# A change to a kernel

A Trainium2 kernel in raw Bass for eight cores. Each change is traced through the code before it is run; then its result is given, and at the end why.

## The inputs

From the reference program:

~~~python
D_MODEL = 1024
BATCH = 1
SEQ = 512
DEPTH = 2
N_MIXERS = 2
N_LAYERS_A = (DEPTH + N_MIXERS - 1) // N_MIXERS
N_LAYERS_B = DEPTH // N_MIXERS
D_FF = 2816
FFN_RESIDUAL_SCALE = 0.5
N_SUBLAYER_NORMS = 6
SGU_DIM = 2 * D_MODEL
SGU_GROUPS = 8
SGU_GROUP_DIM = SGU_DIM // SGU_GROUPS
CHUNK = 128
CONV_DIM = D_MODEL
CONV_WIDTH = 31
EPS = 1e-6
kernel_name = "hybrid_sgu_conformer_conv_macaron"
_drawn_inputs = setup_inputs
def setup_inputs(seed: int = 0) -> dict:
    key = jax.random.key(seed)
    ks = jax.random.split(key, 18)
    f32 = jnp.float32
    nrm = lambda k, shape, scale: (jax.random.normal(k, shape, f32) * scale).astype(f32)
    x = jax.random.normal(ks[0], (BATCH, SEQ, D_MODEL), f32)
    norm_g = 1.0 + nrm(ks[1], (DEPTH, N_SUBLAYER_NORMS, D_MODEL), 0.05)
    ff_w_gate = nrm(ks[2], (DEPTH, 2, D_MODEL, D_FF), D_MODEL ** -0.5)
    ff_w_up = nrm(ks[3], (DEPTH, 2, D_MODEL, D_FF), D_MODEL ** -0.5)
    ff_w_down = nrm(ks[4], (DEPTH, 2, D_FF, D_MODEL), D_FF ** -0.5)
    sgu_w_in = nrm(ks[5], (N_LAYERS_A, D_MODEL, 2 * SGU_DIM), D_MODEL ** -0.5)
    sgu_ln_g = 1.0 + nrm(ks[6], (N_LAYERS_A, SGU_DIM), 0.05)
    sgu_ln_b = nrm(ks[7], (N_LAYERS_A, SGU_DIM), 0.02)
    sgu_w_spatial = nrm(ks[8], (N_LAYERS_A, SGU_GROUPS, CHUNK, CHUNK), CHUNK ** -0.5)
    sgu_b_spatial = 1.0 + nrm(ks[9], (N_LAYERS_A, SGU_GROUPS, CHUNK), 0.1)
    sgu_w_out = nrm(ks[10], (N_LAYERS_A, SGU_DIM, D_MODEL), SGU_DIM ** -0.5)
    conv_w_pw1 = nrm(ks[11], (N_LAYERS_B, D_MODEL, 2 * CONV_DIM), D_MODEL ** -0.5)
    conv_w_dw = nrm(ks[12], (N_LAYERS_B, CONV_WIDTH, CONV_DIM), CONV_WIDTH ** -0.5)
    conv_b_dw = nrm(ks[13], (N_LAYERS_B, CONV_DIM), 0.02)
    conv_ln_g = 1.0 + nrm(ks[14], (N_LAYERS_B, CONV_DIM), 0.05)
    conv_ln_b = nrm(ks[15], (N_LAYERS_B, CONV_DIM), 0.02)
    conv_w_pw2 = nrm(ks[16], (N_LAYERS_B, CONV_DIM, D_MODEL), CONV_DIM ** -0.5)
    return {
        "x": x, "norm_g": norm_g,
        "ff_w_gate": ff_w_gate, "ff_w_up": ff_w_up, "ff_w_down": ff_w_down,
        "sgu_w_in": sgu_w_in, "sgu_ln_g": sgu_ln_g, "sgu_ln_b": sgu_ln_b,
        "sgu_w_spatial": sgu_w_spatial, "sgu_b_spatial": sgu_b_spatial, "sgu_w_out": sgu_w_out,
        "conv_w_pw1": conv_w_pw1, "conv_w_dw": conv_w_dw, "conv_b_dw": conv_b_dw,
        "conv_ln_g": conv_ln_g, "conv_ln_b": conv_ln_b, "conv_w_pw2": conv_w_pw2,
    }
def setup_inputs(seed=0):
    import zlib
    import numpy as np
    out = dict(_drawn_inputs(seed))
    spreads = {}
    factors = {'sgu_ln_b': 6.467, 'conv_ln_b': 5.229}
    for name, (base, spread) in spreads.items():
        noise = np.random.default_rng([zlib.crc32(name.encode()), seed]).standard_normal(out[name].shape)
        drawn = base * np.exp(spread * noise) if base else spread * noise
        out[name] = __import__('jax').numpy.asarray(drawn.astype(out[name].dtype))
    for name, factor in factors.items():
        out[name] = (out[name] * factor).astype(out[name].dtype)
    return out
~~~

## The kernel

This version passes the check below. Parts that the changes do not touch are left out, as marked.

~~~python
from contextlib import ExitStack
import numpy as np
import concourse.bass as bass
from concourse import mybir
F32 = mybir.dt.float32
ACT = mybir.ActivationFunctionType
ALU = mybir.AluOpType
P = 128
CORES = 8
SEQ = 512
D_MODEL = 1024
KT = D_MODEL // P
D_FF = 2816
FT = D_FF // P
SGU_DIM = 2 * D_MODEL
ST = SGU_DIM // P
GROUPS = 8
GD = SGU_DIM // GROUPS
CHUNK = 128
TAPS = 31
EPS = 1e-6
N_NORMS = 12
OWN = SEQ // CORES
BEFORE = 32
MID = BEFORE + OWN
SLOTS = 192
BAND = 32
STRIPS = P // BAND
ALL, M, L = (0, 1, 2, 3, 4, 5), (0, 1, 2), (1, 2)
WIDE = 512
SLABS = 4
PIECE = SLABS * WIDE
HALF = WIDE // 2
Y_WIDE = D_MODEL // STRIPS
FFN_STEPS, SGU_STEPS, CONV_STEPS = 2 * D_FF // WIDE, 2 * SGU_DIM // WIDE, 2 * D_MODEL // WIDE
FFN_SUPERS = ((0, 1, 2, 3), (4, 5, 6, 7), (8, 9, 10))
KIND, SUPERS, OUT_BANDS, OUT_CHUNKS, PRE, POST = range(6)
SUBS = [("ffn", [(n, ALL) for n in FFN_SUPERS], ALL, (3, 4, 4), 0, 1),
        ("sgu", [((0, 1, 2, 3), ALL), ((4, 5, 6, 7), M)], M, (4, 4), 2, 3),
        ("ffn", [(n, M) for n in FFN_SUPERS], M, (3, 4, 4), 4, 5),
        ("ffn", [(n, M) for n in FFN_SUPERS], M, (3, 4, 4), 6, 7),
        ("conv", [((0, 1, 2, 3), M)], L, (4,), 8, 9),
        ("ffn", [(n, L) for n in FFN_SUPERS], L, (4, 3, 2, 1, 1), 10, 11)]
LAST = len(SUBS) - 1
N_IN = [sum(len(steps) for steps, _ in sub[SUPERS]) for sub in SUBS]
N_OUT = [sum(sub[OUT_CHUNKS]) for sub in SUBS]
FIRST_ROW = [sum(2 * N_IN[p] + N_OUT[p] for p in range(q)) for q in range(len(SUBS))]
PIECES = []
for q, sub in enumerate(SUBS):
    PIECES += [("in", q, s, half) for steps, _ in sub[SUPERS] for half in range(2) for s in steps]
    PIECES += [("out", q, j) for j in range(N_OUT[q])]
PLACE = {piece: n for n, piece in enumerate(PIECES)}
FIRST_SLABS = PIECES[:8]
RING = 14
SGU_TABLES_AFTER = 18
def weight_row(piece):
    if piece[0] == "in":
        _, q, s, half = piece
        return FIRST_ROW[q] + 2 * s + half
    _, q, j = piece
    return FIRST_ROW[q] + 2 * N_IN[q] + j
BASE = {("in", 0, 0): 0, ("in", 0, 1): 0, ("in", 0, 2): 0, ("out", 0): 0,
        ("in", 1, 0): 0, ("in", 1, 1): 0, ("mix", 1): 3, ("out", 1): 0,
        ("in", 2, 0): 3, ("in", 2, 1): 0, ("in", 2, 2): 3, ("out", 2): 0,
        ("in", 3, 0): 3, ("in", 3, 1): 0, ("in", 3, 2): 3, ("out", 3): 0,
        ("in", 4, 0): 3, ("out", 4): 0,
        ("in", 5, 0): 2, ("in", 5, 1): 4, ("in", 5, 2): 0, ("out", 5): 2}
def bands_of(phase):
    if phase[0] == "in":
        return SUBS[phase[1]][SUPERS][phase[2]][1]
    return M if phase[0] == "mix" else SUBS[phase[1]][OUT_BANDS]
def bank_of(phase, band):
    return BASE[phase] + bands_of(phase).index(band)
STAYS = [(phase, band) for phase in BASE for band in bands_of(phase)]
def stay_before(phase, band):
    n = STAYS.index((phase, band))
    same = [stay for stay in STAYS[:n] if bank_of(*stay) == bank_of(phase, band)]
    return same[-1] if same else None
def pairs(bands):
    return [bands[n:n + 2] for n in range(0, len(bands), 2)]
def turns():
    found = []
    for q, sub in enumerate(SUBS):
        found.append(("stat", q))
        if sub[KIND] == "ffn":
            found += [("turn", q, n, pair) for n, (_, bands) in enumerate(sub[SUPERS]) for pair in pairs(bands)]
        elif sub[KIND] == "sgu":
            found += [("moment", 0), ("moment", 1)] + [("turn", q, 1, (band,)) for band in M]
        else:
            found += [("turn", q, 0, pair) for pair in pairs(M)] + [("taps",), ("channels", 0), ("channels", 1)]
    return found
TURNS = turns()
TURN_BANKS = (6, 7)
REACH = {0: (0, 1, 2), 1: (1, 2), 2: (2,), 3: (0, 1, 2), 4: (0,), 5: (0,)}
REACH_AT = {b: sum(len(REACH[c]) for c in range(b)) for b in REACH}
N_REACH = sum(len(r) for r in REACH.values())
DVE_TAPS, ACT_TAPS, OWN_TAPS = range(0, 14), range(14, 22), range(22, TAPS)
TAP_SLOTS = 4
CONV_AT = BEFORE - (TAPS - 1)
def sum_order():
    order, dve, act = [], list(DVE_TAPS), list(ACT_TAPS)
    while dve or act:
        order += [dve.pop(0)] if dve else []
        if act and (len(order) % 3 == 2 or not dve):
            order.append(act.pop(0))
    return order
SUM_ORDER = sum_order()
O_NORM = 0
O_DW_B = O_NORM + N_NORMS * KT
O_CLN_G = O_DW_B + KT
O_CLN_B = O_CLN_G + KT
O_DW = O_CLN_B + KT
N_PARAM = O_DW + KT * TAPS
class Signal:
    def __init__(self, sem, events):
        self.sem, self.events = sem, list(events)
        self.count = {e: i + 1 for i, e in enumerate(self.events)}
        self.raised = 0
    def at(self, event):
        return self.sem, self.count[event]
    def now(self, event):
        assert self.events[self.raised] == event, (self.events[self.raised], event)
        self.raised += 1
        return self.sem
def build_trunk(nc, x_in, params, spatial, causal, sgu_gain_shift, sgu_bias, weights, out):
    with ExitStack() as ctx:
        cursor = [-(-nc.sbuf_base // 64) * 64]
        def region(nbytes):
            at = cursor[0]
            cursor[0] += -(-nbytes // 64) * 64
            return at
        def sb(name, shape, at=None):
            n = 4 * int(np.prod(shape[1:]))
            return nc.alloc_sbuf_tensor_at(name, shape, F32, offset=region(n) if at is None else at)
        x_fm = sb("x_fm", [P, KT, SLOTS])
        xs = sb("xs", [P, KT, SLOTS])
        sq = sb("sq", [P, KT, SLOTS])
        add_x = sb("add_x", [P, KT, BAND])
        mid_at = region(4 * max(FT * SLOTS, (6 + 3 + 3) * WIDE + ST * MID, KT * (MID + 3 * OWN) + 2 * TAP_SLOTS * KT * OWN + 3 * OWN))
        h_fm = sb("h_fm", [P, FT, SLOTS], at=mid_at)
        v = sb("v", [P, 6, WIDE], at=mid_at)
        u = sb("u", [P, 3, WIDE], at=mid_at + 4 * 6 * WIDE)
        gated = sb("gated", [P, 3, WIDE], at=mid_at + 4 * 9 * WIDE)
        g_fm = sb("g_fm", [P, ST, MID], at=mid_at + 4 * 12 * WIDE)
        conv_in = sb("conv_in", [P, KT, MID], at=mid_at)
        conv_y = sb("conv_y", [P, KT, OWN], at=mid_at + 4 * KT * MID)
        conv_sq = sb("conv_sq", [P, KT, OWN], at=mid_at + 4 * KT * (MID + OWN))
        z_fm = sb("z_fm", [P, KT, OWN], at=mid_at + 4 * KT * (MID + 2 * OWN))
        taps_at = mid_at + 4 * KT * (MID + 3 * OWN)
        tap_dve = sb("tap_dve", [P, TAP_SLOTS, KT, OWN], at=taps_at)
        tap_act = sb("tap_act", [P, TAP_SLOTS, KT, OWN], at=taps_at + 4 * TAP_SLOTS * KT * OWN)
        ln_at = taps_at + 8 * TAP_SLOTS * KT * OWN
        ln_root = sb("ln_root", [P, OWN], at=ln_at)
        ln_inv = sb("ln_inv", [P, OWN], at=ln_at + 4 * OWN)
        tap_own = sb("tap_own", [P, 2, KT, OWN])
        gate = sb("gate", [P, 2, HALF])
        h = sb("h", [P, 6, HALF])
        y = sb("y", [P, 6, Y_WIDE])
        w_spatial = sb("w_spatial", [P, 6, 2, MID])
        w_causal = sb("w_causal", [P, 6, MID])
        w_mix = sb("w_mix", [P, STRIPS, 2, N_REACH, BAND])
        sgu_gain = sb("sgu_gain", [P, WIDE])
        sgu_shift = sb("sgu_shift", [P, WIDE])
        s_bias = sb("s_bias", [P, 3, 2])
        w_raw = [sb(f"w_raw{slot}", [P, PIECE]) for slot in range(RING)]
        ident = sb("ident", [P, P])
        ones = sb("ones", [P, P])
        same_token = sb("same_token", [P, BAND])
        par = sb("par", [P, N_PARAM])
        eps = sb("eps", [P, 1])
        four_eps = sb("four_eps", [P, 1])
        pre_root = sb("pre_root", [P, 6])
        pre_inv = sb("pre_inv", [P, 6])
        y_stats = sb("y_stats", [P, 6, 6])
        y_mv = sb("y_mv", [P, 6, 2])
        y_ms = sb("y_ms", [P, 6])
        post_root = sb("post_root", [P, 6])
        post_inv = sb("post_inv", [P, 6])
        v_stats = sb("v_stats", [P, 6, 6])
        v_mv = sb("v_mv", [P, 6, 2])
        v_mean = sb("v_mean", [P, 6])
        v_off = sb("v_off", [P, 6])
        v_root = sb("v_root", [P, 6])
        v_inv = sb("v_inv", [P, 6])
        assert cursor[0] <= nc.sbuf_usable_end, (cursor[0], nc.sbuf_usable_end)
        bank = [ctx.enter_context(nc.psum_tensor(f"bank{i}", [P, WIDE], F32)) for i in range(8)]
        gains = par[:, O_NORM:O_DW_B].rearrange("p (n k) -> p n k", k=KT)
        dw_b = par[:, O_DW_B:O_CLN_G].rearrange("p (k o) -> p k o", o=1)
        cln_g, cln_b = par[:, O_CLN_G:O_CLN_B], par[:, O_CLN_B:O_DW]
        dw = par[:, O_DW:N_PARAM].rearrange("p (k j) -> p k j", j=TAPS)
        def col(c):
            return slice(c, c + 1)
        def strip(g):
            return slice(BAND * g, BAND * (g + 1))
        def tokens(band, n=1):
            return slice(BAND * band, BAND * (band + n))
        def gain_row(row):
            return gains[:, row, :].rearrange("p (k o) -> p k o", o=1).broadcast_to([P, KT, BAND])
        def sums(phase, band):
            return bank[bank_of(phase, band)]
        def turn_bank(use):
            return bank[TURN_BANKS[TURNS.index(use) % 2]]
        def square_root_column(phase, band):
            return sums(phase, band)[:, Y_WIDE:Y_WIDE + 1]
        def turned_y(phase, band):
            return sums(phase, band)[:, Y_WIDE:2 * Y_WIDE]
        def out_operand(q, kt, band):
            if q == 1:
                return g_fm[:, kt, tokens(band)]
            if q == 4:
                return z_fm[:, kt, tokens(band - 1)]
            return h_fm[:, kt, tokens(band)]
        def sem(name):
            return ctx.enter_context(nc.semaphore(name))
        is_kind = lambda q, kind: SUBS[q][KIND] == kind
        in_phases = [("in", q, n) for q, sub in enumerate(SUBS) for n in range(len(sub[SUPERS]))]
        in_bands = [(phase, band) for phase in in_phases for band in bands_of(phase)]
        out_bands = [(q, band) for q, sub in enumerate(SUBS) for band in sub[OUT_BANDS]]
        slab_loaded = [sem(f"slab_loaded{n}") for n in range(2 * SLABS)]
        raw_loaded = [sem(f"raw_loaded{slot}") for slot in range(RING)]
        x_loaded = [sem(f"x_loaded{i}") for i in range(2)]
        par_loaded, sgu_loaded, out_stored = sem("par_loaded"), sem("sgu_loaded"), sem("out_stored")
        const_ready = Signal(sem("const_ready"), ["eps", "four_eps", "ones", "zero", "ident", "w_mix"])
        masked = Signal(sem("masked"), [(g, b) for g in range(STRIPS) for b in REACH])
        squared = Signal(sem("squared"), [(0, w) for w in (0, 1, "four", "two", "one")]
                         + [(q, band, w) for q in range(1, len(SUBS)) for band in SUBS[q - 1][OUT_BANDS]
                            for w in ("eight", "four", "two", "one")])
        xs_first = Signal(sem("xs_first"), range(KT))
        func_done = Signal(sem("func_done"), in_bands)
# ... lines 230 to 256 left out
        def raw(piece):
            return w_raw[PLACE[piece] % RING]
        def loaded(piece):
            n = PLACE[piece]
            return raw_loaded[n % RING], 16 * (n // RING + (n % RING >= len(FIRST_SLABS)))
        def complete(phase, band):
            if phase[0] == "mix":
                return mixed.at(band)
            if band != bands_of(phase)[-1]:
                return filled.at((phase, band))
            if phase[0] == "out":
                return used.at(("out", phase[1], N_OUT[phase[1]] - 1))
            return used.at(("in", phase[1], SUBS[phase[1]][SUPERS][phase[2]][0][-1], 1))
        def emptied(phase, band):
            if phase[0] == "mix":
                return mix_gated.at(band)
            if phase[0] == "out":
                return x_step.at((phase[1], band, "gain"))
            return func_done.at((phase, band)) if is_kind(phase[1], "sgu") else made.at((phase, band))
        def turn_emptied(use):
            if use[0] == "stat":
                return rooted.at(("pre", use[1]))
            if use[0] == "moment":
                return rooted.at(("v",)) if use[1] else v_step.at("mean")
            if use[0] == "taps":
                return conv_dve.at("sum")
            if use[0] == "channels":
                return conv_dve.at("centred") if use[1] == 0 else rooted.at(("conv",))
            return turn_copied.at(use)
        block = ctx.enter_context(nc.Block())
        @block.sync
        def _(sp):
            for n in range(2):
                tiles = slice(n * SLABS, (n + 1) * SLABS)
                sp.dma_start(x_fm[:, tiles, :], x_in[:, tiles, :]).then_inc(x_loaded[n], 16)
            for half in range(2):
                for j in range(SLABS):
                    at = slice(j * WIDE, (j + 1) * WIDE)
                    for s in SUBS[0][SUPERS][0][0]:
                        piece = ("in", 0, s, half)
                        sp.dma_start(raw(piece)[:, at], weights[weight_row(piece)][:, at]).then_inc(slab_loaded[SLABS * half + j], 16)
            for n in range(len(FIRST_SLABS), len(PIECES)):
                if n >= RING:
                    sp.wait_ge(*used.at(PIECES[n - RING]))
                sp.dma_start(w_raw[n % RING][:], weights[weight_row(PIECES[n])]).then_inc(raw_loaded[n % RING], 16)
                if n == SGU_TABLES_AFTER:
                    for g in range(STRIPS):
                        for b in ALL:
                            rows, half = strip(b % STRIPS), b // STRIPS
                            sp.dma_start(w_spatial[strip(g), b], spatial[rows, half, 2 * g:2 * g + 2]).then_inc(sgu_loaded, 16)
                            sp.dma_start(w_causal[strip(g), b], causal[rows, half]).then_inc(sgu_loaded, 16)
                        for b in M:
                            sp.dma_start(s_bias[strip(g), b], sgu_bias[strip(b), 2 * g:2 * g + 2]).then_inc(sgu_loaded, 16)
                        columns = slice(g * WIDE, (g + 1) * WIDE)
                        sp.dma_start(sgu_gain[strip(g)], sgu_gain_shift[0, columns].partition_broadcast(BAND)).then_inc(sgu_loaded, 16)
                        sp.dma_start(sgu_shift[strip(g)], sgu_gain_shift[1, columns].partition_broadcast(BAND)).then_inc(sgu_loaded, 16)
            for band in L:
                sp.wait_ge(*x_step.at((LAST, band, "x")))
                sp.dma_start(out[:, :, tokens(band - 1)], x_fm[:, :, tokens(band)]).then_inc(out_stored, 16)
            sp.wait_ge(out_stored, 16 * len(L))
        SGU_DMAS = STRIPS * (2 * len(ALL) + len(M) + 2)
        @block.gpsimd
        def _(pool):
            pool.memset(eps[:], EPS).then_inc(const_ready.now("eps"), 1)
            pool.memset(four_eps[:], 4 * EPS).then_inc(const_ready.now("four_eps"), 1)
            pool.memset(ones[:], 1.0).then_inc(const_ready.now("ones"), 1)
            pool.memset(ident[:], 0.0).then_inc(const_ready.now("zero"), 1)
            pool.wait_ge(*const_ready.at("zero"))
            pool.affine_select(out=ident[:], in_=ident[:], compare_op=ALU.not_equal, fill=1.0, base=0,
                               pattern=[[-1, P]], channel_multiplier=1).then_inc(const_ready.now("ident"), 1)
            pool.memset(w_mix[:], 0.0).then_inc(const_ready.now("w_mix"), 1)
            def squares_first():
                for n in range(2):
                    tiles = slice(n * SLABS, (n + 1) * SLABS)
                    pool.wait_ge(x_loaded[n], 16)
                    pool.tensor_tensor(sq[:, tiles], x_fm[:, tiles], x_fm[:, tiles], ALU.mult).then_inc(squared.now((0, n)), 1)
                for n, before, word in ((4, 1, "four"), (2, "four", "two"), (1, "two", "one")):
                    pool.wait_ge(*squared.at((0, before)))
                    pool.tensor_tensor(sq[:, 0:n], sq[:, 0:n], sq[:, n:2 * n], ALU.add).then_inc(squared.now((0, word)), 1)
            def squares(q, band):
                at = tokens(band)
                pool.wait_ge(*x_step.at((q - 1, band, "x")))
                pool.wait_ge(*turn_done.at(("stat", q - 1)))
                pool.tensor_tensor(sq[:, :, at], x_fm[:, :, at], x_fm[:, :, at], ALU.mult).then_inc(squared.now((q, band, "eight")), 1)
                for n, before, word in ((4, "eight", "four"), (2, "four", "two"), (1, "two", "one")):
                    pool.wait_ge(*squared.at((q, band, before)))
                    pool.tensor_tensor(sq[:, 0:n, at], sq[:, 0:n, at], sq[:, n:2 * n, at], ALU.add).then_inc(squared.now((q, band, word)), 1)
            squares_first()
            pool.wait_ge(sgu_loaded, 16 * SGU_DMAS)
            pool.wait_ge(*const_ready.at("w_mix"))
            for g in range(STRIPS):
                for b in REACH:
                    n, first = len(REACH[b]), BAND * REACH[b][0]
                    to = w_mix[strip(g), g, :, REACH_AT[b]:REACH_AT[b] + n, :].rearrange("p h r t -> p h (r t)")
                    mask = w_causal[strip(g), b:b + 1, first:first + n * BAND].broadcast_to([BAND, 2, n * BAND])
                    pool.tensor_tensor(to, w_spatial[strip(g), b, :, first:first + n * BAND], mask, ALU.mult).then_inc(masked.now((g, b)), 1)
            pool.wait_ge(*masked.at(masked.events[-1]))
            for q in range(1, len(SUBS)):
                for band in SUBS[q - 1][OUT_BANDS]:
                    squares(q, band)
        @block.scalar
        def _(act):
            act.dma_start(par[:], params).then_inc(par_loaded, 16)
            act.preload_act_table(ACT.Sqrt)
            def pre_root_of(q):
                act.wait_ge(*turn_done.at(("stat", q)))
                n = len(SUBS[q][SUPERS][0][1])
                act.activation(pre_root[:, 0:n], turn_bank(("stat", q))[:, 0:n], ACT.Sqrt, scale=1.0 / D_MODEL,
                               bias=eps[:]).then_inc(rooted.now(("pre", q)), 1)
            def function(phase, band):
                _, q, n = phase
                bands = bands_of(phase)
                pos, rows = bands.index(band), slice(0, BAND * len(SUBS[q][SUPERS][n][0]))
                act.wait_ge(*complete(phase, band))
                if pos == 0 and n == 0:
                    act.wait_ge(*pre_scaled.at(q))
                scale = pre_inv[rows, col(pos)]
                src = sums(phase, band)
                if is_kind(q, "sgu"):
                    dst = (v if n == 0 else u)[:, band, :]
                    act.activation(dst, src[:], ACT.Gelu_apprx_tanh, scale=scale).then_inc(func_done.now((phase, band)), 1)
                    return
                i = in_bands.index((phase, band))
                if i >= 2 and not is_kind(in_bands[i - 2][0][1], "sgu"):
                    act.wait_ge(*made.at(in_bands[i - 2]))
                func = ACT.Silu if is_kind(q, "ffn") else ACT.Sigmoid
                act.activation(gate[rows, i % 2, :], src[rows, 0:HALF], func, scale=scale).then_inc(func_done.now((phase, band)), 1)
            def copy_turn(use):
                _, q, n, pair = use
                act.wait_ge(*turn_done.at(use))
                if is_kind(q, "sgu"):
                    src = turn_bank(use)[:].rearrange("p (k i) -> p k i", i=BAND)
                    act.activation(g_fm[:, :, tokens(pair[0])], src, ACT.Copy).then_inc(turn_copied.now(use), 1)
                    return
                steps, many = SUBS[q][SUPERS][n][0], len(pair)
                to = conv_in if is_kind(q, "conv") else h_fm
                dst = to[:, 2 * steps[0]:2 * (steps[-1] + 1), tokens(pair[0], many)].rearrange("p k (t i) -> p t k i", i=BAND)
                src = turn_bank(use)[:].rearrange("p (t k i) -> p t k i", t=2, i=BAND)[:, 0:many, 0:2 * len(steps), :]
                act.activation(dst, src, ACT.Copy).then_inc(turn_copied.now(use), 1)
            def output(q):
                phase = ("out", q)
                ffn = is_kind(q, "ffn")
                for band in SUBS[q][OUT_BANDS]:
                    pos = SUBS[q][OUT_BANDS].index(band)
                    act.wait_ge(*y_moment.at((q, band)))
                    act.activation(post_root[:, col(pos)], square_root_column(phase, band), ACT.Sqrt, scale=1.0 if ffn else 1.0 / STRIPS,
                                   bias=four_eps[:] if ffn else eps[:]).then_inc(rooted.now(("post", q, band)), 1)
                    act.wait_ge(*post_scaled.at((q, band)))
                    act.activation(y[:, pos, :], sums(phase, band)[:, 0:Y_WIDE], ACT.Copy,
                                   scale=post_inv[:, col(pos)]).then_inc(y_scaled.now((q, band)), 1)
            def scaled_taps():
                act.wait_ge(*turn_copied.at(("turn", 4, 0, pairs(M)[-1])))
                for n, j in enumerate(ACT_TAPS):
                    if n >= TAP_SLOTS:
                        act.wait_ge(*tap_added.at(ACT_TAPS[n - TAP_SLOTS]))
                    for k in range(KT):
                        ins = act.activation(tap_act[:, n % TAP_SLOTS, k, :], conv_in[:, k, CONV_AT + j:CONV_AT + j + OWN], ACT.Copy,
                                             scale=dw[:, k, j:j + 1])
                    ins.then_inc(act_tap.now(j), 1)
            act.wait_ge(par_loaded, 16)
            act.wait_ge(*const_ready.at("four_eps"))
            for k in range(KT):
                if k % SLABS == 0:
                    act.wait_ge(x_loaded[k // SLABS], 16)
                act.activation(xs[:, k, :], x_fm[:, k, :], ACT.Copy, scale=gains[:, SUBS[0][PRE], k:k + 1]).then_inc(xs_first.now(k), 1)
            for q, sub in enumerate(SUBS):
                pre_root_of(q)
                act.preload_act_table({"ffn": ACT.Silu, "sgu": ACT.Gelu_apprx_tanh, "conv": ACT.Sigmoid}[sub[KIND]])
                for n, (steps, bands) in enumerate(sub[SUPERS]):
                    if is_kind(q, "sgu") and n == 1:
                        act.preload_act_table(ACT.Sqrt)
                        act.wait_ge(*turn_done.at(("moment", 1)))
                        act.activation(v_root[:], turn_bank(("moment", 1))[:, 0:len(ALL)], ACT.Sqrt, scale=1.0 / STRIPS, bias=eps[:]).then_inc(rooted.now(("v",)), 1)
                        act.preload_act_table(ACT.Gelu_apprx_tanh)
                    for band in bands:
                        function(("in", q, n), band)
                    for use in TURNS:
                        if use[0:3] == ("turn", q, n):
                            copy_turn(use)
                if is_kind(q, "conv"):
                    scaled_taps()
                    act.preload_act_table(ACT.Sqrt)
                    act.wait_ge(*conv_dve.at("centred"))
                    act.activation(conv_sq[:], conv_y[:], ACT.Square).then_inc(conv_act.now("squares"), 1)
                    act.wait_ge(*turn_done.at(("channels", 1)))
                    act.activation(ln_root[:], turn_bank(("channels", 1))[:, 0:OWN], ACT.Sqrt, scale=1.0 / D_MODEL,
                                   bias=eps[:]).then_inc(rooted.now(("conv",)), 1)
                    act.preload_act_table(ACT.Silu)
                    act.wait_ge(*conv_dve.at("scaled"))
                    for k in range(KT):
                        act.activation(z_fm[:, k, :], conv_y[:, k, :], ACT.Silu, scale=cln_g[:, k:k + 1],
                                       bias=cln_b[:, k:k + 1]).then_inc(conv_act.now(("z", k)), 1)
                act.preload_act_table(ACT.Sqrt)
                output(q)
        @block.vector
        def _(dve):
            def pre_inverse(q):
                n = len(SUBS[q][SUPERS][0][1])
                dve.wait_ge(*rooted.at(("pre", q)))
                dve.reciprocal(pre_inv[:, 0:n], pre_root[:, 0:n]).then_inc(pre_scaled.now(q), 1)
            def gate_product(phase, band):
                _, q, n = phase
                pos, rows = bands_of(phase).index(band), slice(0, BAND * len(SUBS[q][SUPERS][n][0]))
                i = in_bands.index((phase, band))
                if h_turn_before(i) is not None:
                    dve.wait_ge(*turn_done.at(h_turn_before(i)))
                dve.wait_ge(*func_done.at((phase, band)))
                dve.scalar_tensor_tensor(out=h[rows, i % 6, :], in0=sums(phase, band)[rows, HALF:], scalar=pre_inv[rows, col(pos)],
                                         in1=gate[rows, i % 2, :], op0=ALU.mult, op1=ALU.mult).then_inc(made.now((phase, band)), 1)
            def h_turn_before(i):
                if i < 6 or is_kind(in_bands[i - 6][0][1], "sgu"):
                    return None
                (_, q, n), band = in_bands[i - 6]
                return [t for t in TURNS if t[0:3] == ("turn", q, n) and band in t[3]][0]
            def y_moments(q, band):
                pos = SUBS[q][OUT_BANDS].index(band)
                dve.wait_ge(*complete(("out", q), band))
                dve.bn_stats(out=y_stats[:, pos, :], in_=sums(("out", q), band)[:, 0:Y_WIDE]).then_inc(y_step.now((q, band, "stats")), 1)
                dve.wait_ge(*y_step.at((q, band, "stats")))
                dve.bn_aggr(out=y_mv[:, pos, :], in_=y_stats[:, pos, :]).then_inc(y_step.now((q, band, "mv")), 1)
                dve.wait_ge(*y_step.at((q, band, "mv")))
                dve.scalar_tensor_tensor(out=y_ms[:, col(pos)], in0=y_mv[:, pos, 0:1], scalar=y_mv[:, pos, 0:1], in1=y_mv[:, pos, 1:2],
                                         op0=ALU.mult, op1=ALU.add).then_inc(y_step.now((q, band, "ms")), 1)
            def post_inverse(q, band):
                pos = SUBS[q][OUT_BANDS].index(band)
                dve.wait_ge(*rooted.at(("post", q, band)))
                dve.reciprocal(post_inv[:, col(pos)], post_root[:, col(pos)]).then_inc(post_scaled.now((q, band)), 1)
            def new_x(q, band):
                at = tokens(band)
                dve.wait_ge(*y_turned.at((q, band)))
                dve.tensor_tensor(add_x[:], turned_y(("out", q), band).rearrange("p (k i) -> p k i", i=BAND), gain_row(SUBS[q][POST]),
                                  ALU.mult).then_inc(x_step.now((q, band, "gain")), 1)
                dve.wait_ge(*x_step.at((q, band, "gain")))
                dve.tensor_tensor(x_fm[:, :, at], x_fm[:, :, at], add_x[:], ALU.add).then_inc(x_step.now((q, band, "x")), 1)
                if q < LAST:
                    dve.wait_ge(*x_step.at((q, band, "x")))
                    dve.tensor_tensor(xs[:, :, at], x_fm[:, :, at], gain_row(SUBS[q + 1][PRE]), ALU.mult).then_inc(x_step.now((q, band, "xs")), 1)
# ... lines 494 to 507 left out
            def v_moments():
# ... lines 509 to 513 left out
                dve.wait_ge(*turn_done.at(("moment", 0)))
                dve.tensor_scalar(v_mean[:], turn_bank(("moment", 0))[:, 0:6], 1.0 / STRIPS, None, ALU.mult).then_inc(v_step.now("mean"), 1)
                dve.wait_ge(*v_step.at("mean"))
                dve.tensor_tensor(v_off[:], v_mv[:, :, 0], v_mean[:], ALU.subtract).then_inc(v_step.now("off"), 1)
# ... lines 518 to 531 left out
            def convolution():
# ... lines 533 to 535 left out
                for n, j in enumerate(OWN_TAPS):
                    dve.tensor_tensor(tap_own[:, n % 2], conv_in[:, :, CONV_AT + j:CONV_AT + j + OWN], tap_weight(j),
                                      ALU.mult).then_inc(own_tap.now((j, "mul")), 1)
                    taken = tap_products(taken, 1)
                    dve.wait_ge(*own_tap.at((j, "mul")))
                    if n:
                        dve.wait_ge(*own_tap.at((OWN_TAPS[n - 1], "add")))
                    before = conv_y[:] if n else dw_b.broadcast_to([P, KT, OWN])
                    dve.tensor_tensor(conv_y[:], tap_own[:, n % 2], before, ALU.add).then_inc(own_tap.now((j, "add")), 1)
                    taken = tap_products(taken, 1)
                dve.wait_ge(*tap_added.at(SUM_ORDER[-1]))
                dve.wait_ge(*own_tap.at((OWN_TAPS[-1], "add")))
                summed = turn_bank(("taps",))[:].rearrange("p (k n) -> p k n", n=OWN)
                dve.tensor_tensor(conv_y[:], summed, conv_y[:], ALU.add).then_inc(conv_dve.now("sum"), 1)
                dve.wait_ge(*turn_done.at(("channels", 0)))
                dve.scalar_tensor_tensor(out=conv_y[:], in0=on_tiles(turn_bank(("channels", 0))[:, 0:OWN]), scalar=-1.0 / D_MODEL, in1=conv_y[:],
                                         op0=ALU.mult, op1=ALU.add).then_inc(conv_dve.now("centred"), 1)
                dve.wait_ge(*rooted.at(("conv",)))
# ... lines 554 to 556 left out
            def tap_weight(j):
                return dw[:, :, j:j + 1].broadcast_to([P, KT, OWN])
            def on_tiles(ap):
                return ap.rearrange("p (o n) -> p o n", o=1).broadcast_to([P, KT, OWN])
            def tap_products(first, n):
                last = min(first + n, len(DVE_TAPS))
                for i in range(first, last):
                    j = DVE_TAPS[i]
                    if i >= TAP_SLOTS:
                        dve.wait_ge(*tap_added.at(DVE_TAPS[i - TAP_SLOTS]))
                    dve.tensor_tensor(tap_dve[:, i % TAP_SLOTS], conv_in[:, :, CONV_AT + j:CONV_AT + j + OWN], tap_weight(j),
                                      ALU.mult).then_inc(dve_tap.now(j), 1)
                return last
            dve.wait_ge(*const_ready.at("ident"))
            dve.tensor_reduce(same_token[:], ident[:].rearrange("p (g i) -> p i g", g=STRIPS), mybir.AxisListType.X,
                              ALU.add).then_inc(token_ready.now("same"), 1)
            dve.wait_ge(par_loaded, 16)
# ... lines 574 to 594 left out
        def _(pe):
            def wait_turn_bank(use):
                n = TURNS.index(use)
                if n >= len(TURN_BANKS):
                    pe.wait_ge(*turn_emptied(TURNS[n - len(TURN_BANKS)]))
            def wait_sums(phase, band):
                before = stay_before(phase, band)
                if before:
                    pe.wait_ge(*emptied(*before))
            def in_tile(q, n, half, j, band):
# ... lines 605 to 610 left out
                if (q, n) == (0, 0) and band == bands[0]:
                    pe.wait_ge(*xs_first.at(k))
                    pe.wait_ge(slab_loaded[k], 16 * STRIPS)
                for g, s in enumerate(steps):
                    piece = ("in", q, s, half)
                    if (q, n) != (0, 0) and band == bands[0] and j == 0:
                        pe.wait_ge(*loaded(piece))
                    ins = pe.matmul(sums(phase, band)[strip(g), :], xs[:, k, tokens(band)], raw(piece)[:, j * WIDE:(j + 1) * WIDE],
                                    start=(k == 0), stop=(k == KT - 1))
                    if last and j == SLABS - 1:
# ... lines 621 to 623 left out
            def stat(q):
                use = ("stat", q)
                wait_turn_bank(use)
                bands = SUBS[q][SUPERS][0][1]
                for pos, band in enumerate(bands):
                    pe.wait_ge(*squared.at((q, band, "one") if q else (0, "one")))
                    for g in range(STRIPS):
                        ins = pe.matmul(turn_bank(use)[strip(g), col(pos)], sq[:, 0, tokens(band)], ones[:, 0:1], start=True, stop=True)
                ins.then_inc(turn_done.now(use), 1)
            def turn(use):
                _, q, n, pair = use
                wait_turn_bank(use)
                if is_kind(q, "sgu"):
                    pe.wait_ge(*mix_gated.at(pair[0]))
                    to = turn_bank(use)[:].rearrange("p (g m i) -> p m g i", g=STRIPS, i=BAND)
                    for m in range(STRIPS):
                        ins = pe.transpose(to[:, m], gated[:, pair[0], m * P:(m + 1) * P], ident[:])
                    ins.then_inc(turn_done.now(use), 1)
                    return
                phase, many = ("in", q, n), len(SUBS[q][SUPERS][n][0])
                rows = BAND * many
                to = turn_bank(use)[:].rearrange("p (t g m i) -> p t m g i", t=2, g=STRIPS, i=BAND)
                for t, band in enumerate(pair):
                    pe.wait_ge(*made.at((phase, band)))
# ... lines 648 to 651 left out
            def out_tiles(q, j, band):
# ... lines 653 to 658 left out
                for kk in range(2):
                    kt = 2 * j + kk
                    for g in range(STRIPS):
                        at = kk * D_MODEL + g * Y_WIDE
                        ins = pe.matmul(sums(phase, band)[strip(g), 0:Y_WIDE], out_operand(q, kt, band), raw(piece)[:, at:at + Y_WIDE],
                                        start=(kt == 0), stop=(kt == 2 * N_OUT[q] - 1))
                if band == bands[-1]:
# ... lines 666 to 668 left out
            def wait_operand(q, j, band):
                if is_kind(q, "ffn"):
                    n, bands = next((n, bands) for n, (steps, bands) in enumerate(SUBS[q][SUPERS]) if j in steps)
                    pair = next(pair for pair in pairs(bands) if band in pair)
                    pe.wait_ge(*turn_copied.at(("turn", q, n, pair)))
                elif is_kind(q, "sgu"):
                    pe.wait_ge(*turn_copied.at(("turn", q, 1, (band,))))
                else:
                    pe.wait_ge(*conv_act.at(("z", 2 * j + 1)))
            def mean_square(q, band):
                pe.wait_ge(*y_step.at((q, band, "ms")))
                pos = SUBS[q][OUT_BANDS].index(band)
                for g in range(STRIPS):
                    ins = pe.matmul(square_root_column(("out", q), band)[strip(g)], same_token[:], y_ms[:, col(pos)], start=True, stop=True)
                ins.then_inc(y_moment.now((q, band)), 1)
            def turn_back(q, band):
                pe.wait_ge(*y_scaled.at((q, band)))
                pos = SUBS[q][OUT_BANDS].index(band)
                to = turned_y(("out", q), band).rearrange("p (g m i) -> p m g i", g=STRIPS, i=BAND)
                for m in range(2):
                    ins = pe.transpose(to[:, m], y[:, pos, m * P:(m + 1) * P], ident[:])
                ins.then_inc(y_turned.now((q, band)), 1)
            def v_moment(n):
                use = ("moment", n)
                wait_turn_bank(use)
                pe.wait_ge(*v_step.at("var" if n else (ALL[-1], "mv")))
                for g in range(STRIPS):
                    ins = pe.matmul(turn_bank(use)[strip(g), 0:len(ALL)], same_token[:], v_mv[:, :, n], start=True, stop=True)
                ins.then_inc(turn_done.now(use), 1)
            def mix(to):
                wait_sums(("mix", 1), to)
                if to == 0:
                    pe.wait_ge(*masked.at(masked.events[-1]))
                of = [b for b in ALL if to in REACH[b]]
                for n in range(2):
                    for b in of:
                        if n == 0:
                            pe.wait_ge(*v_step.at((b, "norm")))
                        for g in range(STRIPS):
                            at = slice(n * GD, (n + 1) * GD)
                            ins = pe.matmul(sums(("mix", 1), to)[strip(g), at], w_mix[:, g, n, REACH_AT[b] + REACH[b].index(to), :], v[:, b, at],
                                            start=(b == of[0]), stop=(b == of[-1]))
                ins.then_inc(mixed.now(to), 1)
            def add_taps():
                wait_turn_bank(("taps",))
                for n, j in enumerate(SUM_ORDER):
                    made_by, slots, of = (act_tap, tap_act, ACT_TAPS) if j in ACT_TAPS else (dve_tap, tap_dve, DVE_TAPS)
                    pe.wait_ge(*made_by.at(j))
                    pe.matmul(turn_bank(("taps",))[:], ident[:], slots[:, of.index(j) % TAP_SLOTS].rearrange("p k n -> p (k n)"),
                              start=(n == 0), stop=(n == len(SUM_ORDER) - 1)).then_inc(tap_added.now(j), 1)
            def channel_sums(n):
                use = ("channels", n)
                wait_turn_bank(use)
                pe.wait_ge(*(conv_act.at("squares") if n else conv_dve.at("sum")))
                of = conv_sq if n else conv_y
                for k in range(KT):
                    ins = pe.matmul(turn_bank(use)[:, 0:OWN], ones[:], of[:, k, :], start=(k == 0), stop=(k == KT - 1))
                ins.then_inc(turn_done.now(use), 1)
            def in_chunk(q, n, half, middle, after):
                bands = SUBS[q][SUPERS][n][1]
                for pos, band in enumerate(bands):
                    for j in range(SLABS):
                        in_tile(q, n, half, j, band)
                        if j == 1 and pos == 0:
                            middle()
                    after(pos)
            def first_chunk():
                for j in range(SLABS):
                    for band in SUBS[0][SUPERS][0][1]:
                        in_tile(0, 0, 0, j, band)
            def out_chunk(q, pieces, middle, after):
                for pos, band in enumerate(SUBS[q][OUT_BANDS]):
                    for n, j in enumerate(pieces):
                        wait_operand(q, j, band)
                        out_tiles(q, j, band)
                        if n == len(pieces) // 2 - 1:
                            middle(pos)
                    after(pos)
            def nothing(*_):
                return
            def turns_of(q, n):
                return [use for use in TURNS if use[0:3] == ("turn", q, n)]
            def one_of(uses, pos):
                if pos < len(uses):
                    turn(uses[pos])
# ... lines 754 to 759 left out
                    def middle():
                        if len(bands) > 2:
                            turn_back(q - 1, before)
                        mean_square(q - 1, last)
                    def after(pos):
                        if pos == 0:
                            turn_back(q - 1, last)
# ... lines 767 to 771 left out
                def middle(pos):
                    if pos >= 2:
                        turn_back(q, bands[pos - 2])
                def after(pos):
                    before(pos)
                    if pos >= 1:
                        mean_square(q, bands[pos - 1])
# ... lines 779 to 784 left out
            def out_chunks(q, first_after):
                at = 0
                for n, many in enumerate(SUBS[q][OUT_CHUNKS]):
                    pieces = range(at, at + many)
                    at += many
                    after = first_after if n == 0 else nothing
                    if n == len(SUBS[q][OUT_CHUNKS]) - 1:
                        last_out_chunk(q, pieces, after)
                    else:
                        out_chunk(q, pieces, nothing, after)
            def feed_forward(q):
                first_super(q)
                supers = SUBS[q][SUPERS]
                for n in range(1, len(supers)):
                    in_chunk(q, n, 0, nothing, lambda pos, n=n: one_of(turns_of(q, n - 1), pos))
                    in_chunk(q, n, 1, nothing, nothing)
                out_chunks(q, lambda pos: one_of(turns_of(q, len(supers) - 1), pos))
            def spatial_gating(q):
                first_super(q)
                in_chunk(q, 1, 0, nothing, lambda pos: v_moment(pos) if pos < 2 else None)
                in_chunk(q, 1, 1, nothing, nothing)
                uses = turns_of(q, 1)
                mix(0)
                mix(1)
                turn(uses[0])
                mix(2)
                turn(uses[1])
                out_chunks(q, lambda pos: one_of(uses[2:], pos))
            def convolution(q):
                first_super(q)
                for use in turns_of(q, 0):
                    turn(use)
                add_taps()
                for n in range(2):
                    channel_sums(n)
                out_chunks(q, nothing)
# ... lines 821 to 824 left out
def slots_of(core):
    chunk, second = divmod(core, 2)
    own = np.arange(core * OWN, (core + 1) * OWN)
    if second:
        before, earlier = own[0] - BEFORE + np.arange(BEFORE), np.arange(chunk * CHUNK, own[0] - BEFORE)
    elif chunk:
        before, earlier = own[0] - BEFORE + np.arange(BEFORE), np.arange((chunk - 1) * CHUNK, own[0] - BEFORE)
    else:
        before, earlier = np.full(BEFORE, -1), np.arange(0)
    rest = np.full(SLOTS - MID, -1)
    rest[:len(earlier)] = earlier
    return np.concatenate([before, own, rest])
def in_pieces(parts):
    width = WIDE // len(parts)
    tiled = [w.reshape(KT, P, -1, width) for w in parts]
    steps = np.concatenate(tiled, axis=3)
    return steps.reshape(2, SLABS, P, -1, WIDE).transpose(3, 0, 2, 1, 4).reshape(-1, P, PIECE)
def out_pieces(w):
    return w.reshape(-1, 2, P, D_MODEL).transpose(0, 2, 1, 3).reshape(-1, P, PIECE)
def kernel(x, norm_g, ff_w_gate, ff_w_up, ff_w_down, sgu_w_in, sgu_ln_g, sgu_ln_b, sgu_w_spatial, sgu_b_spatial,
# ... lines 845 to 850 left out
    def ffn(i, n):
        return [in_pieces((gate[i, n], up[i, n])), out_pieces(down[i, n])]
# ... lines 853 to 864 left out
    x_tokens = f(x).reshape(SEQ, KT, P)
    w_spatial, b_spatial = f(sgu_w_spatial)[0], f(sgu_b_spatial)[0]
    in_maps = []
    for core in range(CORES):
        slots = slots_of(core)
        there = slots >= 0
        x_core = np.zeros((P, KT, SLOTS), x_tokens.dtype)
        x_core[:, :, there] = x_tokens[slots[there]].transpose(2, 1, 0)
        to, of = slots[None, :MID], slots[:, None]
        same = (to >= 0) & (of >= 0) & (to // CHUNK == of // CHUNK)
        placed = np.zeros((GROUPS, 2 * P, MID), w_spatial.dtype)
        s_at, t_at = np.nonzero(same)
        placed[:, s_at, t_at] = w_spatial[:, slots[t_at] % CHUNK, slots[s_at] % CHUNK]
        causal = np.zeros((2 * P, MID), np.float32)
        causal[:SLOTS] = same & (of <= to)
        bias = np.zeros((MID, GROUPS), b_spatial.dtype)
        mid_there = there[:MID]
        bias[mid_there] = b_spatial[:, slots[:MID][mid_there] % CHUNK].T
        in_maps.append({**shared, "x_in": x_core,
                        "spatial": np.ascontiguousarray(placed.reshape(GROUPS, 2, P, MID).transpose(2, 1, 0, 3)),
                        "causal": np.ascontiguousarray(causal.reshape(2, P, MID).transpose(1, 0, 2)), "sgu_bias": bias})
    nc = bacc.Bacc("TRN2", target_bir_lowering=False, num_devices=CORES)
    args = {name: nc.dram_tensor(name, a.shape, mybir.dt.from_np(a.dtype), kind="ExternalInput").ap()
            for name, a in in_maps[0].items()}
    out = nc.dram_tensor("out", (P, KT, OWN), F32, kind="ExternalOutput").ap()
# ... lines 890 to 894 left out
~~~

## The check

Each version is built for the chip and then run in the instruction-level simulator with its race detector on. The run must end, and the outputs must be finite and agree with the reference within bounds. A version can fail by a data race, a semaphore race, a deadlock, NaN or inf, wrong values, a read of memory that it has not written, or a refusal by the build. The simulator fills memory that was never written with NaN and refuses most reads of bytes that still belong to an earlier tile.

## Change 1, to the kernel above

~~~diff
--- before.py
+++ after.py
@@ -51,7 +51,7 @@
     PIECES += [("out", q, j) for j in range(N_OUT[q])]
 PLACE = {piece: n for n, piece in enumerate(PIECES)}
 FIRST_SLABS = PIECES[:8]
-RING = 14
+RING = 16
 SGU_TABLES_AFTER = 18
 def weight_row(piece):
     if piece[0] == "in":
@@ -152,13 +152,16 @@
         ln_at = taps_at + 8 * TAP_SLOTS * KT * OWN
         ln_root = sb("ln_root", [P, OWN], at=ln_at)
         ln_inv = sb("ln_inv", [P, OWN], at=ln_at + 4 * OWN)
-        tap_own = sb("tap_own", [P, 2, KT, OWN])
+        w_spatial = sb("w_spatial", [P, 6, 2, MID], at=mid_at + 4 * FT * SLOTS)
+        w_causal = sb("w_causal", [P, 6, MID], at=mid_at + 4 * (FT * SLOTS + 12 * MID))
+        assert FT * SLOTS + 18 * MID <= (6 + 3 + 3) * WIDE + ST * MID
         gate = sb("gate", [P, 2, HALF])
-        h = sb("h", [P, 6, HALF])
-        y = sb("y", [P, 6, Y_WIDE])
-        w_spatial = sb("w_spatial", [P, 6, 2, MID])
-        w_causal = sb("w_causal", [P, 6, MID])
-        w_mix = sb("w_mix", [P, STRIPS, 2, N_REACH, BAND])
+        h_at = region(4 * 6 * HALF)
+        h = sb("h", [P, 6, HALF], at=h_at)
+        y = sb("y", [P, 6, Y_WIDE], at=h_at)
+        mix_at = region(4 * STRIPS * 2 * N_REACH * BAND)
+        w_mix = sb("w_mix", [P, STRIPS, 2, N_REACH, BAND], at=mix_at)
+        tap_own = sb("tap_own", [P, 2, KT, OWN], at=mix_at)
         sgu_gain = sb("sgu_gain", [P, WIDE])
         sgu_shift = sb("sgu_shift", [P, WIDE])
         s_bias = sb("s_bias", [P, 3, 2])
@@ -344,6 +347,7 @@
             squares_first()
             pool.wait_ge(sgu_loaded, 16 * SGU_DMAS)
             pool.wait_ge(*const_ready.at("w_mix"))
+            pool.wait_ge(*squared.at((0, "one")))
             for g in range(STRIPS):
                 for b in REACH:
                     n, first = len(REACH[b]), BAND * REACH[b][0]
@@ -428,6 +432,7 @@
                         act.wait_ge(*turn_done.at(("moment", 1)))
                         act.activation(v_root[:], turn_bank(("moment", 1))[:, 0:len(ALL)], ACT.Sqrt, scale=1.0 / STRIPS, bias=eps[:]).then_inc(rooted.now(("v",)), 1)
                         act.preload_act_table(ACT.Gelu_apprx_tanh)
+                        act.wait_ge(*masked.at(masked.events[-1]))
                     for band in bands:
                         function(("in", q, n), band)
                     for use in TURNS:
~~~

### Trace

1. Hunks in order.
 - `RING = 14` becomes 16: two more `w_raw` slots, two more `raw_loaded` semaphores, and new `PLACE[piece] % RING` and `used` indices.
 - `w_spatial` and `w_causal` move into the `mid_at` region after `h_fm`, with an assert on their extent.
 - `y` takes the address of `h`.
 - `tap_own` takes the address of `w_mix`.
 - Pool waits for `squared.at((0, "one"))` before the mask products.
 - ACT waits for the last `masked` event before `function` of SGU super 1.

2. Ring arithmetic. `loaded` returns `16 * (n // RING + (n % RING >= 8))`. Piece 8 uses slot 8: 0+1, so 16, its first raw load. Piece 15 also gives 16. Piece 16 uses slot 0, whose first contents came through `slab_loaded`: 1+0, so 16. Piece 24 uses slot 8: 1+1, so 32, its second load. Slots 0 to 7 hold exactly `FIRST_SLABS`, so the formula matches the loads issued.

3. Can a slot be overwritten early, or SP stall? `if n >= RING: sp.wait_ge(*used.at(PIECES[n - RING]))` makes piece 16 wait for piece 0 and the last piece wait for the one 16 before it, which is the previous occupant of that slot. One slot therefore never has two loads in flight on its semaphore. A deeper ring only weakens the waits. At `n == 18` SP has waited for `used` of piece 2, a first-super piece that needs only x, parameters, slabs and the first constants. The table loads do not depend on `masked`, so no cycle forms there. The semaphore total rises by two and, by the printed lists, stays below the 256 on the core, of which some are reserved.

4. Space, in fp32 words per partition.
 - `x_fm`, `xs`, `sq`: 4608; `add_x`: 256.
 - Middle region: the maximum of 22*192 = 4224, 6144+1536 = 7680 and 2304+4096+192 = 6592, so 7680.
 - `gate` 512, `h`/`y` 1536, `w_mix` 4*2*11*32 = 2816.
 - Gain and shift 1024, `s_bias` 16 after padding.
 - Raw slots 16*2048 = 32768.
 - `ident`, `ones`, `same_token`: 288; `par`: 368.
 - The small columns padded to 64 bytes: 304.
 The sum is 52176 words, or 208704 bytes. The Trainium skill's SBUF page gives about 208 KiB usable, 212992 bytes, which leaves 4288 before the base offset. The former layout differed by -16384 for two slots and +4096+6144+4608+2304 for the separate buffers: 209472 bytes. The new total is 768 bytes smaller than one that fitted, so the assert on `cursor[0]` holds.

5. Which words do the moved tables cover? `w_spatial` spans 4224 to 5376 in the middle region and `w_causal` 5376 to 5952; the assert compares 5952 with 7680. `h_fm` ends at 4224, so `h_fm` of sublayer 0 does not touch them. `v` ends at 3072. `u` spans 3072 to 4608, so `u[2]` (4096 to 4608) overlaps. `gated` spans 4608 to 6144 and overlaps. `g_fm` starts at 6144. In the convolution `tap_dve` spans 2304 to 4352 and `tap_act` follows, a later reuse. All offsets are multiples of 64 bytes.

6. Can `u` or `gated` be written while the Pool still reads the tables? ACT writes `u` in `function(("in", 1, 1), band)`, now after `act.wait_ge(*masked.at(masked.events[-1]))`. That count is 4*6 = 24, reached only when every product has completed, and the products follow `pool.wait_ge(sgu_loaded, 16 * SGU_DMAS)` with 4*(12+3+2) = 68 transfers, all of them. So the DMA writes, the Pool reads and the ACT write are in order.

7. The lines that write `gated` are left out. Is any use of that buffer in sublayer 1 ordered? Pool runs `pool.wait_ge(*masked.at(masked.events[-1]))` before any `squares(1, band)`. `stat(1)` waits for those squares, `pre_root_of(1)` for `stat(1)`, `pre_inverse(1)` for the root, and ACT's first `function` of sublayer 1 for `pre_scaled`. Any value derived from SGU activations hence follows all masks. `mix(0)` repeats the wait as well. The overlap with `gated` closes whatever step of sublayer 1 writes it. Later `tap_dve` and `tap_act` writes come through sublayers 2 to 4 and are further downstream.

8. Does the added ACT wait deadlock? `masked` needs the table DMAs, the `w_mix` memset and `squared` (0, "one"), none of which needs ACT's sublayer-1 work. By step 7 ACT could not have reached that point before the masks were done. The added Pool wait names the fifth `squared` event, raised by `squares_first()` just above it, so it returns.

9. `y` over `h`, within one sublayer: can ACT write `y[pos]` while PE transposes `h`? `output(q)` waits for `y_moment`, raised by `mean_square`, which needs `y_step` "ms", hence the completed output sums of that band. Output chunks of an ffn follow the turns: in sublayer 0 the last super's three turns run in chunk 0's `after`, before the last chunk. The TensorE page states that matmuls complete in program order, so the turns have finished reading `h`. In the convolution the turns precede `add_taps()` and all output chunks.

10. `y` over `h`, across sublayers: can `gate_product` of sublayer q+1 write `h` while `turn_back(q, last)` still reads `y`? The first product waits for `func_done`, whose `function` waits for `pre_scaled.at(q+1)`. That needs `stat(q+1)`, which loops over every band of the sublayer; each band's square waits for `x_step (q, band, "x")`, and `new_x` waits for `y_turned.at((q, band))`. The band sets agree: ALL after 0, M after 1, 2 and 3, L after 4. So every `y` read is finished first, even for h slot 0 and the last `y` band. After the SGU, `h_turn_before` returns None for some i, but the same chain orders the older `h` reads.

11. `tap_own` over `w_mix`: 1024 words within 2816. The last `w_mix` reads are in `mix(2)`; DVE writes `tap_own` from `conv_in`, which holds sublayer-4 data produced from `x_fm` after the SGU output. The DVE wait on `conv_in` is left out, but the `x_step` waits of `new_x(1..3)` precede it on DVE's queue and depend on every mix. Nothing reads `w_mix` afterwards. `tap_own` is written by "mul" before each "add" reads it.

12. Forecast: a pass. The riskiest access is `gate_product` writing `h` over the previous `y`; it is closed by `dve.wait_ge(*y_turned.at((q, band)))` for all bands. The overlap of `u[2]` with `w_spatial` is closed by the new `masked` wait. The remaining doubt lies in left-out lines, none of which appears to bear the new ordering alone.

Verdict before the run: it passes the check (chance of passing: 94 in 100).

### Result

The version passed the check. It also gave the right result on a Trainium2 chip.

## Why change 1 passed

A near version failed with a data race:

~~~text
RaceCondition: Serialization hazard (Pool instruction with Q7 core 2 reading SBUF partitions 32-47 then Pool instruction with Q7 core 0 reading SBUF partitions 32-47): the earlier instruction is Pool instruction #16 and engine Pool is only synchronized with Pool instructions through #15 when the current instruction issues; two Q7 cores both reading, or both writing, the same 16 SBUF partitions at the same time can corrupt data and hang the Pool engine (seen on trn2 hardware). Make the Pool engine wait for the earlier instruction's completion before it issues the current one.
Earlier instruction:
[cut]
~~~

From that version to this one:

~~~diff
--- before.py
+++ after.py
@@ -348,4 +348,5 @@
             pool.wait_ge(sgu_loaded, 16 * SGU_DMAS)
             pool.wait_ge(*const_ready.at("w_mix"))
+            pool.wait_ge(*squared.at((0, "one")))
             for g in range(STRIPS):
                 for b in REACH:
~~~

The tightest place is Pool's passage from `squares_first()` to the mask products. The ("one") add reads all 128 partitions of `sq`, so core 2 reads 32-47. The products with `g` = 1 start at partition 32, so core 0 reads 32-47. The added `pool.wait_ge(*squared.at((0, "one")))` waits for that add's completion first.

Without that line the near version raced. The message as shown gives an id for the earlier instruction, and cores and partitions for both. #16 is the ("one") add, the only Pool instruction that the added wait newly orders: the earlier sums and the `w_mix` memset were already waited for. The later instruction is a `g` = 1 product, since only those start at partition 32. The rule on two reads is the message's. The GPSIMD page states that consecutive Pool instructions are no barrier between cores, but its example is a stale read.

The starting kernel lacks the line. There `RING = 14` made SP, before the tables at n = 18, wait for `used` of piece 4, ("in", 0, 0, 1). If `stat(0)` precedes that use on PE (`first_super` is left out), `sgu_loaded` implied the add was done. `RING = 16` moves the wait to piece 2, ("in", 0, 2, 0), a first-half piece, and the race in the near version shows that the order is lost. `u[2]`, which the moved `w_spatial` overlaps, is ordered by ACT's `masked` wait, and already by the chain of step 7 without it.

The trace in hindsight. The forecast was right; Steps 6, 7 and 10 closed the new overlaps of `u`, `gated`, `y` and `h`. The gap is in steps 3 and 8. Step 3 noted that the deeper ring weakens the waits and found piece 2 at n = 18, but looked only for slot reuse and cycles. Step 8 tested the added Pool wait for deadlock only and never asked which hazard it closes. Step 12 named `gate_product` as the riskiest access and did not mention the Pool wait. The result bears out step 7 on `gated` and step 11 on `conv_in`, whose lines are left out, for the simulated run; one right chip run is evidence, not proof of every schedule.

To carry over. When a deeper ring makes a DMA queue wait for an earlier piece, check which other orders rested on the old wait, including Pool compute instructions with different start partitions whose Q7 cores read the same 16 partitions.
